# A change to a kernel

A Trainium2 kernel in raw Bass. Each change is traced through the code before it is run; then its result is given, and at the end why.

## The inputs

From the reference program:

~~~python
D_MODEL = 1024
BATCH = 1
SEQ = 256
DEPTH = 2
GRID_W = 64
CTX_LEN = 256
HEAD_DIM = 64
ATTN_SCALE = HEAD_DIM ** -0.5
BLOCK = 128
N_MIX_HEADS = D_MODEL // HEAD_DIM
A_HEADS = N_MIX_HEADS // 2
A_KV_HEADS = A_HEADS // 4
A_WINDOW = 128
B_HEADS = N_MIX_HEADS - A_HEADS
NA_KH_MAX = 8
NA_KW = 16
NA_QCOLS = 16
NA_KCOLS = 32
C_HEADS = D_MODEL // (2 * HEAD_DIM)
C_VDIM = 2 * HEAD_DIM
ROPE_THETA = 10000.0
ROPE_AXIS_DIM = HEAD_DIM // 2
FF_DIM = 256 * math.ceil(8 * D_MODEL / (3 * 256))
N_EXPERTS = 8
TOP_K = 2
EXPERT_FF = 7 * D_MODEL // 2
LN_EPS = 1e-5
N_EVEN = (DEPTH + 1) // 2
N_ODD = DEPTH // 2
DN_ALPHA = (2 * DEPTH) ** 0.25
DN_BETA = (8 * DEPTH) ** -0.25
MASK_VALUE = -1e30
A_Q = A_HEADS * HEAD_DIM
A_KV = A_KV_HEADS * HEAD_DIM
B_W = B_HEADS * HEAD_DIM
AB_SPLITS = [A_Q, A_Q + A_KV, A_Q + 2 * A_KV, A_Q + 2 * A_KV + B_W, A_Q + 2 * A_KV + 2 * B_W]
AB_IN = A_Q + 2 * A_KV + 3 * B_W
AB_OUT = A_Q + B_W
C_QK = C_HEADS * 2 * HEAD_DIM
~~~

The reference program's inputs, by name, type and shape:

~~~text
x: float32 [1, 256, 1024]
c: float32 [1, 1024]
ctx: float32 [1, 256, 1024]
c_ctx: float32 [1024]
w_mod: float32 [2, 1024, 6144]
b_mod: float32 [2, 6144]
ln_g: float32 [2, 2, 1024]
ln_b: float32 [2, 2, 1024]
w_in_ab: float32 [1, 1024, 2304]
w_out_ab: float32 [1, 1024, 1024]
sink_a: float32 [1, 8]
rpb_b: float32 [1, 8, 15, 31]
w_in_c: float32 [1, 1024, 3072]
w_out_c: float32 [1, 1024, 1024]
lam_c: float32 [1, 4, 64]
subln_c: float32 [1, 128]
w_ffn_up: float32 [1, 1024, 5632]
w_ffn_down: float32 [1, 2816, 1024]
w_router: float32 [1, 1024, 8]
w_exp_up: float32 [1, 8, 1024, 7168]
w_exp_down: float32 [1, 8, 3584, 1024]
~~~

## The kernel

This version passes the check below. Parts that the changes do not touch are left out, as marked.

~~~python
import math
from contextlib import ExitStack
import numpy as np
import concourse.bass as bass
from concourse import mybir
F32 = mybir.dt.float32
F32R = mybir.dt.float32r
U32 = mybir.dt.uint32
I32 = mybir.dt.int32
ALU = mybir.AluOpType
ACT = mybir.ActivationFunctionType
AX = mybir.AxisListType
P = 128
D = 1024
KT = D // P
SEQ = 256
CTX = 256
BLK = 4
TOK = BLK * P
DEPTH = 2
HD = 64
GRID_W = 64
# ... lines 23 to 27 left out
KH_MAX = 8
NKW = 16
# ... lines 30 to 35 stand in the diff
EPS = 1e-5
ALPHA = (2 * DEPTH) ** 0.25
SCALE = HD ** -0.5
MASK = -1e30 / SCALE
LAM_INIT = 0.8 - 0.6 * math.exp(-0.3)
# ... lines 41 to 47 stand in the diff
DR = 2 * ROWS - 1
DC = 2 * NKW - 1
ZL = 2 * GRID_W - 1
C_ID, C_ROT, C_MA, C_MB, C_COS, C_SIN, C_IOTA, C_ADD = 0, 128, 256, 768, 832, 1088, 1344, 1352
C_ALL = 1354
# ... lines 53 to 56 left out
NC = NE * PARTS
# ... lines 58 to 77 left out
    col = (np.arange(P) % GRID_W)[:, None]
# ... lines 79 to 82 left out
    half = HD // 2
# ... lines 84 to 115 left out
def trunk(nc, x, ctx_in, vecs, consts, item_consts, w_mod, ln_g, ln_b, w_in_ab, w_out_ab, sink_a, rpb, w_in_c,
          w_out_c, lam_c, subln, w_up, w_down, w_router, w_eup, w_edown, out):
    ctx = ExitStack()
    with ctx:
        base = 16512
        def sb(name, shape, dt, off):
            return nc.alloc_sbuf_tensor_at(name, shape, dt, offset=base + off)
        def sem(name):
            return ctx.enter_context(nc.semaphore(name))
        K = 1024
        X = sb("X", [P, BLK, D], F32, 0)
        HH = sb("HH", [P, KT, TOK], F32R, 16 * K)
        HL = sb("HL", [P, KT, TOK], F32R, 32 * K)
        ROWS_AT = sb("ROWS_AT", [P, KT, TOK], F32, 32 * K)
        RAW = sb("RAW", [P, RING, CW], F32, 48 * K)
        WH = sb("WH", [P, 2, CW], F32R, 80 * K)
        WL = sb("WL", [P, 2, CW], F32R, 96 * K)
        CN = sb("CN", [P, C_ALL], F32, 112 * K)
# ... lines 134 to 140 stand in the diff
        LAMP = sb("LAMP", [P, 4 * HD], F32, o); o += 1024
        SUBC = sb("SUBC", [P, 1], F32, o); o += 32
        SM = sb("SM", [P, 384], F32, o); o += 1536
        IDX = sb("IDX", [P, 8], U32, o); o += 32
        R0 = 125 * K
        assert o <= R0, o
        F = sb("F", [P, KT, TOK], F32, R0)
# ... lines 148 to 153 left out
        S = sb("S", [P, 2, 4, 512], F32, R0 + 58 * K)
        PT = sb("PT", [P, 2, 512], F32, R0 + 74 * K)
        PT0 = sb("PT0", [P, 4, 512], F32, R0 + 74 * K)
# ... lines 157 to 166 stand in the diff
        TMP = sb("TMP", [P, 512], F32, R0 + 80 * K)
        WR = sb("WR", [P, KT, NE], F32, R0 + 81 * K + 1024)
# ... lines 169 to 191 left out
        GATE3 = sb("GATE3", [P, D], F32, 16 * K)
        TMP3 = sb("TMP3", [P, 512], F32, 20 * K)
# ... lines 194 to 212 left out
        ACC = [sb(f"ACC{i}", [P, 512], F32, at) for i, at in enumerate((108 * K, 110 * K, R0 + 82624, o))]
# ... lines 214 to 216 left out
        SU = lambda g: SM[:, 32 + (g % 2) * 4:36 + (g % 2) * 4]
# ... lines 218 to 224 left out
        ST6 = SM[:, 96:144].rearrange("p (b s) -> p b s", b=4)
        MV = SM[:, 144:152].rearrange("p (b s) -> p b s", b=4)
        SV = SM[:, 152:156]
        SQ = SM[:, 156:160]
        RS = SM[:, 160:164]
        NMR = SM[:, 164:168]
# ... lines 231 to 242 left out
        PS = ctx.enter_context(nc.psum_tensor("PS", [P, 8, 512], F32))
        fbias = nc.dram_tensor("bias_rows", [B_HEADS * DR, GRID_W, ZL], F32, kind="Internal").ap()
        ident = CN[:, C_ID:C_ID + P]
        def mod_row(n):
            return ROWS_AT[:, n % 2 * 4:n % 2 * 4 + 4, TOK - P:TOK]
        chunks = []
# ... lines 249 to 253 left out
        for n0 in (0, 256, 512, 768, 1024, 1280, 1536):
# ... lines 255 to 257 left out
        C_OUT0 = len(chunks)
        for nh in range(2):
            for kh in range(2):
                move_chunk(w_out_ab[0], nh * 512, kh)
        C_UP = len(chunks)
        for st in range(FT // 2):
# ... lines 264 to 271 stand in the diff
            stat_chunk(wc, i * 256)
        for nh in range(2):
# ... lines 274 to 276 left out
        for nh in range(2):
            for kh in range(2):
                move_chunk(w_out_c[0], nh * 512, kh)
        C_MOE = len(chunks)
        loads = []
# ... lines 282 to 288 stand in the diff
        assert m_next == DEPTH * N_MOD
        pos = {("mod", m): m for m in range(2 * MOD_PRE)}
        pos.update({key: 2 * MOD_PRE + i for i, key in enumerate(loads)})
        def raw(kind, c):
            return RAW[:, pos[kind, c] % RING, :]
# ... lines 294 to 301 stand in the diff
        s_wr = sem("router_weights_landed")
# ... lines 303 to 305 left out
        s_modused = sem("mod_chunk_used")
# ... lines 307 to 312 stand in the diff
        s_modrow = sem("mod_row_copied")
        s_modcol = sem("mod_columns_in_psum")
        s_modc = sem("mod_columns_ready")
# ... lines 316 to 320 left out
        s_hps = sem("h_transposed")
        s_hf = sem("h_modulated")
        s_hr = sem("h_split")
# ... lines 324 to 326 left out
        s_rope = sem("rope_done")
# ... lines 328 to 346 left out
        s_gate = sem("gate_rows_ready")
        s_lnr = sem("norm_rows_landed")
        s_lnr3 = sem("last_norm_rows_landed")
        s_yps = sem("sublayer_out_in_psum")
        s_yread = sem("sublayer_out_read")
        s_var = sem("variance_ready")
        s_std = sem("deviation_ready")
        s_rs = sem("norm_scale_ready")
        s_xh = sem("normalised_block")
        s_ln = sem("norm_block_done")
        s_up = sem("up_in_psum")
        s_silg = sem("ffn_silu_done")
        s_mul = sem("ffn_product_done")
        s_gh = sem("ffn_hi_ready")
        s_gl = sem("ffn_lo_ready")
        s_dn = sem("ffn_down_chunk_done")
        s_cm = sem("item_constants_landed")
# ... lines 364 to 405 left out
        s_lame = sem("lambda_exp_done")
# ... lines 407 to 413 stand in the diff
        def n_keys(l, b):
            return CTX if l == 0 and b < 2 else TOK
# ... lines 416 to 419 left out
        def turn1_bank(q, half):
            return ((0, 1), (6, 7))[q][half]
        def osb1(q):
# ... lines 423 to 433 stand in the diff
            if g < 2:
# ... lines 435 to 477 left out
        used = []
        t, kh_n, y_n = 0, 0, 0
        for l in range(2):
# ... lines 481 to 484 left out
            for nh in range(2):
                kh_n += 1
                y_n += len(ln_blocks(2 * l))
# ... lines 488 to 494 stand in the diff
            slot = q % MRING
# ... lines 496 to 508 left out
        def count_load(eng):
            eng.wait_ge(s_tab, 1)
# ... lines 511 to 517 stand in the diff
                sp.dma_start(raw("mod", m), w_mod[l, nb, kh]).then_inc(landed("mod", m)[0], 16)
            for c in range(2 * MOD_PRE):
                if c >= RING:
                    sp.wait_ge(s_modused, c - RING + 1)
                load_mod(c)
            order_of = {v: k for k, v in pos.items()}
            for what, c in loads:
                before, cb = order_of[pos[what, c] - RING]
                sp.wait_ge(s_lo if before == "weight" else s_modused, cb + 1)
# ... lines 527 to 552 left out
        def _(gp):
# ... lines 554 to 579 left out
            for p in range(3):
# ... lines 581 to 584 left out
                gp.dma_start(LNR[:, 0, :], ln_g[p // 2, p % 2].partition_broadcast(P)).then_inc(s_lnr, 16)
                gp.dma_start(LNR[:, 1, :], ln_b[p // 2, p % 2].partition_broadcast(P)).then_inc(s_lnr, 16)
# ... lines 587 to 590 left out
        def _(pe):
            mm = nc.tensor.matmul
            def mm3(ps, ah, al, bh, bl, start, stop):
# ... lines 594 to 601 stand in the diff
                    at = (n % NB_MOD * 4 + j) * 2
                    last = mm(PS[:, bank, at:at + 2], mod_row(n)[:, j, :], CN[:, C_ADD:C_ADD + 2],
                              start=True, stop=True)
                return last
            def mod_half(n, kh, bank):
                pe.wait_ge(*landed("mod", 2 * n + kh))
                w = kview("m", raw("mod", 2 * n + kh))
                for k in range(4):
                    last = mm(PS[k * LANE:(k + 1) * LANE, bank, :], ST[:, kh * 4 + k, :], w[:, k, :],
                              start=(kh == 0), stop=(kh == 1))
                last.then_inc(s_modused, 1)
            def mod_rows(n0, n1, bank):
                for n in range(n0, n1):
                    if n - n0 >= 2:
                        pe.wait_ge(s_modrow, n - 1)
                    for kh in range(2):
                        mod_half(n, kh, n % 2)
# ... lines 619 to 628 stand in the diff
            def h_phase(h):
                bs = ln_blocks(h) if h == 3 else (0, 1, 2, 3)
                if h == 0:
                    pe.wait_ge(s_x, 64)
                    pe.wait_ge(s_modc, 1)
                else:
# ... lines 635 to 655 stand in the diff
                return c % 2
            def rope(l, i, tiles):
                for n, tt, j in rope_tiles(l, i):
                    pe.wait_ge(s_qdr, tiles)
                    if n >= 2:
                        pe.wait_ge(s_rope, n - 1)
                    mm(PS[:, 6 + n % 2, 0:SEQ], CN[:, C_ROT:C_ROT + P], tt[:, j, CTX:TOK],
                       start=True, stop=True).then_inc(s_rps, 1)
            def project(l):
# ... lines 665 to 672 left out
                def standing(w, cols, toks):
# ... lines 674 to 680 stand in the diff
                    return fill
                def plain(n0):
# ... lines 683 to 834 left out
                turn_block(1)
# ... lines 836 to 847 stand in the diff
                            tk = slice(b * P, (b + 1) * P)
# ... lines 849 to 852 left out
                            if kh == 1:
                                last.then_inc(s_yps, 1)
                        if kh == 0:
# ... lines 856 to 895 stand in the diff
                pe.wait_ge(s_wr, 16)
                pe.wait_ge(s_cm, 16)
                for i in range(2):
                    for k in range(KT):
                        last = mm(PS[:, i, 0:NE], F[:, k, (2 + i) * P:(3 + i) * P], WR[:, k, :],
# ... lines 901 to 932 left out
            def experts():
# ... lines 934 to 1095 left out
                pe.wait_ge(s_gev, n_it * KT + KT)
                pe.wait_ge(s_y, n_it * 10 + 10)
                gates(3)
                pe.wait_ge(s_gate, 12)
                scatter(0, 6)
                scatter(1, 7)
            h_phase(0)
# ... lines 1103 to 1113 stand in the diff
            h_phase(3)
# ... lines 1115 to 1117 left out
        def _(act):
            fn = nc.scalar.activation
            done = [0]
            def split(upto):
                for c in range(done[0], min(upto, C_MOE)):
# ... lines 1123 to 1129 stand in the diff
                fn(ST[:, :, s], VT[:, 96 + 8 * s:104 + 8 * s], ACT.Silu).then_inc(s_silu, 1)
            def mod_row_out(n, bank):
                act.wait_ge(s_modused, 2 * n + 2)
                fn(mod_row(n), PS[:, bank, :].rearrange("p (j q) -> p j q", j=4), ACT.Copy)\
                    .then_inc(s_modrow, 1)
            for n in range(MOD_PRE):
                mod_row_out(n, n % 2)
            act.wait_ge(s_lam, 1)
# ... lines 1138 to 1146 stand in the diff
                        last = fn(F[:, dt, lo:lo + 256], PS[:, dt % 4, lo:lo + 256], ACT.Identity,
                                  bias=MODC[:, l, seg * 8 + dt, s:s + 1],
                                  scale=MODC[:, l, (seg + 1) * 8 + dt, s:s + 1])
                    last.then_inc(s_hf, 1)
# ... lines 1151 to 1245 left out
            def gates(p):
                n = (0, 4, 8, 10)[p]
                for s in ((0, 1) if p < 2 else (1,)):
# ... lines 1249 to 1274 stand in the diff
                else:
# ... lines 1276 to 1287 stand in the diff
                for j in range(2):
                    act.wait_ge(s_up, 4 * st + j + 1)
                    if st >= 1:
                        act.wait_ge(s_mul, 2 * st - 1 + j)
# ... lines 1292 to 1312 stand in the diff
                act.wait_ge(s_gx, i + 1)
                fn(EV[:, 1:2], EV[:, 0:1], ACT.Exp).then_inc(s_ge, 1)
            act.wait_ge(*used[C_MOE - 1])
            def gathered(i, dt):
                act.wait_ge(s_gat, i * KT + (dt + 1))
                ps = PS[:, 7 if dt % 2 == 0 else 1, 0:SLOTS]
                shift, scale = MODC[:, 1, 24 + dt, 0:1], MODC[:, 1, 32 + dt, 0:1]
# ... lines 1320 to 1429 left out
        def _(dve):
# ... lines 1431 to 1435 left out
            def link(ins):
                ins.then_inc(chain_sem[0], 1)
                chain[0] += 1
                dve.wait_ge(chain_sem[0], term[0] + chain[0])
# ... lines 1440 to 1450 stand in the diff
            prod = SM[:, 240:368].rearrange("p (a c) -> p a c", a=2)
            link(v.tensor_tensor(prod, lp[:, :, 0, :], lp[:, :, 1, :], ALU.mult))
            v.reduce_sum(LT[:, 0:2], prod, AX.X).then_inc(s_lam, 1)
            link(v.tensor_scalar(SUBC[:, :], SUBC[:, :], 1.0 - LAM_INIT, None, ALU.mult))
            for l in range(DEPTH):
                for seg in (1, 4):
                    at = VT[:, l * 48 + seg * 8:l * 48 + seg * 8 + 8]
                    link(v.tensor_scalar(at, at, 1.0, None, ALU.add))
            mod_batches = [0]
            def mod_columns(n0, n1, bank):
                mod_batches[0] += 1
                dve.wait_ge(s_modcol, mod_batches[0])
                l, nb = divmod(n0, NB_MOD)
                nb, ne = nb * 4, (nb + n1 - n0) * 4
                ps = PS[:, bank, nb * 2:ne * 2].rearrange("p (n s) -> p n s", s=2)
                v.tensor_tensor(MODC[:, l, nb:ne, :], ps, VT[:, l * 48 + nb:l * 48 + ne].unsqueeze(2)
                                .to_broadcast([P, ne - nb, 2]), ALU.add).then_inc(s_modc, 1)
# ... lines 1468 to 1471 left out
            def mask_biases():
                dve.wait_ge(s_bl, 16 * ROWS * ROWS)
                for b in range(2):
# ... lines 1475 to 1497 stand in the diff
                dve.wait_ge(s_zero, 1)
                def front(gi, b, g):
                    nk = n_keys(0, b)
# ... lines 1501 to 1555 left out
                for i, (b, g) in enumerate(gs):
# ... lines 1557 to 1560 left out
                    if 1 <= i <= MOD_ATT:
                        n = MOD_PRE + i - 1
                        mod_columns(n, n + 1, 6)
# ... lines 1564 to 1569 stand in the diff
                    for j in range(4):
# ... lines 1571 to 1627 left out
                mean_squares(1)
# ... lines 1629 to 1657 stand in the diff
                dve.wait_ge(*((s_lnr3, 32) if p == 3 else (s_lnr, 32 * (p + 1))))
                for i, b in enumerate(bs):
                    xb = X[:, b, :]
                    dve.wait_ge(s_xh, ln_before[p] + i + 1)
# ... lines 1662 to 1676 stand in the diff
                if l == 0:
# ... lines 1678 to 1680 left out
                c0 = C_OUT0 if l == 0 else C_OUT1
# ... lines 1682 to 1716 stand in the diff
                link(v.tensor_copy(LG, PS[:, i, 0:NE]))
# ... lines 1718 to 1720 left out
                v.tensor_tensor(EV[:, 0:1], M8[:, 1:2], M8[:, 0:1], ALU.subtract).then_inc(s_gx, 1)
# ... lines 1722 to 1893 left out
def kernel(**inputs):
    import concourse.bacc as bacc
# ... lines 1896 to 1902 stand in the diff
    given["consts"] = shape_constants()
# ... lines 1904 to 1906 left out
    for name in INPUTS:
        a = given[name]
        arrays["in_" + name] = a
        args.append(nc.dram_tensor("in_" + name, a.shape, mybir.dt.from_np(a.dtype), kind="ExternalInput").ap())
    args.append(nc.dram_tensor("out_0", (1, SEQ, D), F32, kind="ExternalOutput").ap())
    trunk(nc, *args)
    return run_bass_kernel_spmd(nc, [arrays], core_ids=[0]).results[0]["out_0"]
~~~

## The check

Each version is built for the chip and then run in the instruction-level simulator with its race detector on. The run must end, and the outputs must be finite and agree with the reference within bounds. A version can fail by a data race, a semaphore race, a deadlock, NaN or inf, wrong values, a read of memory that it has not written, or a refusal by the build. The simulator fills memory that was never written with NaN and refuses most reads of bytes that still belong to an earlier tile. The race detector takes semaphore waits and drains, with what follows from them, as order. Queue order serves between TensorE's matmuls and transposes, except in the row-tile case below; on another engine it does not order a compute instruction's write after an earlier compute instruction's read, whatever the distance. It also counts as data races, when nothing orders them, two engines on one PSUM bank and 32-partition quadrant, reads included; two matmuls from different row tiles of one tiling mode into one bank and quadrant; and two Pool instructions in which different Q7 cores both read or both write the same 16 partitions, the cores being counted from each operand's start partition. A wait on an engine's compute instruction covers its earlier compute instructions. Most reads of SBUF or PSUM bytes last written under another tensor's name are refused, padding included.

## Change 1, to the kernel above

~~~diff
--- before.py
+++ after.py
@@ -30,6 +30,7 @@
 WINDOW = 128
 FF = 2816
 FT = FF // P
+DU = 1 + (FT - 2) // 4
 NE = 8
 EFF = 3584
 EFT = EFF // P
@@ -41,7 +42,7 @@
 CW = 2048
 NB_MOD = 6 * D // 512
 N_MOD = NB_MOD * 2
-MOD_PRE, MOD_ATT, MOD_GAP = 4, 13, (4, 3)
+MOD_PRE, MOD_ATT, MOD_DOWN = 4, 13, (5, 2)
 LANE = 32
 RING = 4
 MRING = 7
@@ -134,7 +135,7 @@
         o = 112 * K + 5440
         assert 4 * C_ALL <= 5440
         ZERO = sb("ZERO", [P, 512], F32, o); o += 2048
-        VT = sb("VT", [P, 112], F32, o); o += 448
+        VT = sb("VT", [P, 160], F32, o); o += 640
         ST = sb("ST", [P, KT, LANE], F32, o); o += 1024
         MODC = sb("MODC", [P, DEPTH, 48, 2], F32, o); o += 768
         SINK = sb("SINK", [P, A_HEADS], F32, o); o += 32
@@ -157,10 +158,11 @@
         OSB = sb("OSB", [P, D], F32, R0 + 78 * K)
         OSBX = sb("OSBX", [P, D], F32, R0 + 52 * K)
         VR = sb("VR", [112, P], F32, R0 + 62 * K)
+        VRN = sb("VRN", [48, P], F32, R0 + 62 * K + 512)
         ZP = sb("ZP", [B_HEADS * DR, ZL + 1], F32, R0 + 64 * K)
         GT = sb("GT", [P, FT, TOK], F32, R0)
-        GH = sb("GH", [P, 2, 2, TOK], F32R, R0 + 44 * K)
-        GL = sb("GL", [P, 2, 2, TOK], F32R, R0 + 52 * K)
+        GH = sb("GH", [P, 2, 4, TOK], F32R, R0 + 44 * K)
+        GL = sb("GL", [P, 2, 4, TOK], F32R, 16 * K)
         T = sb("T", [P, 2, 512], F32, R0 + 60 * K)
         GATE = sb("GATE", [P, 2, D], F32, R0 + 64 * K)
         LNR = sb("LNR", [P, 2, D], F32, R0 + 72 * K)
@@ -264,8 +266,10 @@
             stat_chunk(w_up[0], st * 256)
             stat_chunk(w_up[0], FF + st * 256)
         C_DN = len(chunks)
-        for j in range(FT // 2):
-            chunks.append(("d", w_down[0][j * 256:(j + 1) * 256, :].rearrange("(k p) n -> p k n", p=P)))
+        units = [(nh, u, 2 if u == 0 else 4, 0 if u == 0 else 4 * u - 2) for nh in range(2) for u in range(DU)]
+        for nh, u, nk, k0 in units:
+            rows = w_down[0][k0 * P:(k0 + nk) * P, nh * 512:(nh + 1) * 512]
+            chunks.append(("h" if u == 0 else "m", rows.rearrange("(k p) n -> p k n", p=P)))
         C_IN1 = len(chunks)
         wc = w_in_c[0]
         for i in range(8):
@@ -282,7 +286,7 @@
         m_next = 2 * MOD_PRE
         for c in range(C_MOE):
             loads.append(("weight", c))
-            rows_here = {C_OUT0: MOD_ATT, C_UP: MOD_GAP[0], C_IN1: MOD_GAP[1]}.get(c, 0)
+            rows_here = {C_OUT0: MOD_ATT, C_DN + DU + 2: 1, C_DN + DU + 3: 1}.get(c, int(C_DN < c <= C_DN + MOD_DOWN[0]))
             for _ in range(2 * rows_here):
                 loads.append(("mod", m_next))
                 m_next += 1
@@ -294,8 +298,10 @@
         def landed(kind, c):
             return s_landed[pos[kind, c] % RING], 16 * (pos[kind, c] // RING + 1)
         def kview(kind, t):
-            k = {"s": 8, "m": 4, "d": 2}[kind]
-            return t.rearrange("p (k n) -> p k n", k=k)
+            k = {"s": 8, "m": 4, "h": 2}[kind]
+            return t[:, 0:CW // 2 if kind == "h" else CW].rearrange("p (k n) -> p k n", k=k)
+        def width(c):
+            return CW // 2 if chunks[c][0] == "h" else CW
         s_const = sem("constants_landed")
         s_x = sem("x_landed")
         s_small = sem("small_inputs_landed")
@@ -307,6 +313,7 @@
         s_hi = sem("weights_hi_ready")
         s_lo = sem("weights_lo_ready")
         s_khalf = sem("first_contraction_half_used")
+        s_fold = sem("norm_rows_folded")
         s_vt = sem("vectors_transposed")
         s_vtc = sem("vectors_copied")
         s_silu = sem("silu_c_ready")
@@ -407,7 +414,7 @@
         s_dve = sem("vector_chain")
         groups = [[(b, g) for b in range(4) for g in range(4)], [(b, g) for b in (2, 3) for g in range(4)]]
         NG0 = len(groups[0])
-        assert MOD_ATT <= NG0 - 3 and MOD_PRE + MOD_ATT + sum(MOD_GAP) == DEPTH * NB_MOD
+        assert MOD_ATT <= NG0 - 3 and MOD_PRE + MOD_ATT + sum(MOD_DOWN) == DEPTH * NB_MOD
         g_base = [0, NG0]
         pt_base = [0, 4 * NG0]
         NPT = 4 * NG0 + 2 * len(groups[1])
@@ -423,11 +430,22 @@
             return OSB if q == 0 else OSBX
         def ln_blocks(p):
             return (0, 1, 2, 3) if p < 2 else (2, 3)
+        h_before = [0, KT, 3 * KT, 5 * KT, 6 * KT]
         ln_before = [0, 4, 8, 10, 12]
         y_read = [0, 8, 16, 20]
         y_before = [0, 8, 8, 12]
         NT0 = 4 + 1 + 4 + 4 + 4 + 4
         NT1 = 8 + 8 + 8
+        def half_place(half, dt):
+            return (0, 4, 1, 5)[dt // 2] + 2 * half, dt % 2 * 2 * P
+        def gate_bank(p, s, half):
+            return (0 if p == 1 else 4) + s * 2 + half
+        def down_hi(i):
+            return GH[:, i % 2, :, :]
+        def down_lo(i):
+            return GH[:, 0, 2:4, :] if i == 0 else GL[:, i % 2, :, :]
+        def y_bank(p, nh, b):
+            return ((1 - nh) if p == 1 else nh) * 4 + b
         def head_of(l, g, j):
             if l == 1:
                 return 2 * g + j // 2, j % 2, 2 * g + j // 2
@@ -488,7 +506,7 @@
                 used += [(s_khalf, kh_n), (s_yps, y_n)]
             if l == 0:
                 used += [(s_up, 2 * i + 2) for i in range(FT)]
-                used += [(s_dn, j + 1 + (j == FT // 2 - 1)) for j in range(FT // 2)]
+                used += [(s_dn, nh * (DU + 3) + u + 1 + 3 * (u == DU - 1)) for nh, u, _, _ in units]
         assert len(used) == C_MOE and t == NT0 + NT1
         block = ctx.enter_context(nc.Block())
         def expert_raw(q):
@@ -511,7 +529,8 @@
             return eng.value_load(TAB[0:1, 0:1], min_val=2, max_val=NE)
         @block.sync
         def _(sp):
-            sp.dma_start(VR[:, :], vecs).then_inc(s_const, 16)
+            sp.dma_start(VR[:, :], vecs[0:112, :]).then_inc(s_const, 16)
+            sp.dma_start(VRN[:, :], vecs[112:160, :]).then_inc(s_const, 16)
             sp.dma_start(CN[:, :], consts).then_inc(s_const, 16)
             def load_mod(m):
                 l, nb, kh = m // N_MOD, m // 2 % NB_MOD, m % 2
@@ -594,8 +613,9 @@
                 mm(ps, ah, bh, start=start, stop=False)
                 mm(ps, ah, bl, start=False, stop=False)
                 return mm(ps, al, bh, start=False, stop=stop)
-            pe.wait_ge(s_const, 32)
-            nc.tensor.transpose(PS[:, 7, 0:112], VR[:, :], CN[0:112, C_ID:C_ID + 112]).then_inc(s_vt, 1)
+            pe.wait_ge(s_const, 48)
+            nc.tensor.transpose(PS[:, 7, 0:112], VR[:, :], CN[0:112, C_ID:C_ID + 112])
+            nc.tensor.transpose(PS[:, 7, 112:160], VRN[:, :], CN[0:48, C_ID:C_ID + 48]).then_inc(s_vt, 1)
             def mod_columns(n, bank):
                 pe.wait_ge(s_modrow, n + 1)
                 for j in range(4):
@@ -619,10 +639,6 @@
                     if n > n0:
                         mod_columns(n - 1, bank)
                 mod_columns(n1 - 1, bank).then_inc(s_modcol, 1)
-            def mod_gap(p):
-                pe.wait_ge(s_yread, 8 * p + 4)
-                n0 = MOD_PRE + MOD_ATT + sum(MOD_GAP[:p])
-                mod_rows(n0, n0 + MOD_GAP[p], 3)
             pe.wait_ge(s_silu, 2)
             pe.wait_ge(s_stz, 1)
             mod_rows(0, MOD_PRE, 2)
@@ -635,21 +651,31 @@
                     pe.wait_ge(s_ln, ln_before[h])
                 for dt in range(KT):
                     if dt >= 4:
-                        pe.wait_ge(s_hf, 8 * h + dt - 3)
-                    if dt == 3 and h in (1, 2):
-                        pe.wait_ge(s_modc, 1 + MOD_ATT + h)
+                        pe.wait_ge(s_hf, h_before[h] + dt - 3)
                     for b in bs:
                         last = nc.tensor.transpose(PS[:, dt % 4, b * P:(b + 1) * P],
                                                    X[:, b, dt * P:(dt + 1) * P], ident)
                     last.then_inc(s_hps, 1)
+            def h_halves(h):
+                for half in range(2):
+                    for j in range(2):
+                        b = 2 * half + j
+                        pe.wait_ge(s_xh, ln_before[h - 1] + b + 1)
+                        if j == 0:
+                            pe.wait_ge(s_yread, y_read[h - 1] + 4 + 2 * half + 2)
+                        for dt in range(KT):
+                            bank, at = half_place(half, dt)
+                            last = nc.tensor.transpose(PS[:, bank, at + j * P:at + (j + 1) * P],
+                                                       X[:, b, dt * P:(dt + 1) * P], ident)
+                            if j == 1:
+                                last.then_inc(s_hps, 1)
             def gates(p):
                 l, seg = p // 2, 2 if p % 2 == 0 else 5
                 for s, st in ((0, 1), (1, 0)) if l == 0 else ((1, 0),):
                     for half in range(2):
                         for j in range(4):
                             col = MODC[:, l, seg * 8 + half * 4 + j, st:st + 1].to_broadcast([P, P])
-                            last = mm(PS[:, 4 + s * 2 + half, j * P:(j + 1) * P], col, ident,
-                                      start=True, stop=True)
+                            last = nc.tensor.transpose(PS[:, gate_bank(p, s, half), j * P:(j + 1) * P], col, ident)
                         last.then_inc(s_gps, 1)
             def split_ready(c):
                 pe.wait_ge(s_lo, c + 1)
@@ -674,7 +700,10 @@
                     def fill(ps):
                         for k in range(KT):
                             if t[0] == t0:
-                                pe.wait_ge(s_hr, 16 * l + k + 1)
+                                if l == 0:
+                                    pe.wait_ge(s_hr, k + 1)
+                                elif k % 2 == 0:
+                                    pe.wait_ge(s_hr, 2 * KT + KT // 2 + k // 2 + 1)
                             last = mm3(ps, cols(WH, w, k), cols(WL, w, k), HH[:, k, toks], HL[:, k, toks],
                                        k == 0, k == KT - 1)
                         return last
@@ -836,12 +865,11 @@
             def project_out(l):
                 c = C_OUT0 if l == 0 else C_OUT1
                 pe.wait_ge(s_otr, 16 if l == 0 else 20)
+                pe.wait_ge(s_modc, 1 + MOD_ATT + 2 * l)
                 gates(2 * l)
                 for nh in range(2):
                     if nh == 1:
                         pe.wait_ge(s_gate, 4 if l == 0 else 10)
-                        if l == 0:
-                            pe.wait_ge(s_modc, 1 + MOD_ATT)
                     for kh in range(2):
                         w = split_ready(c)
                         for b in ln_blocks(2 * l):
@@ -856,40 +884,67 @@
                             last.then_inc(s_khalf, 1)
                         c += 1
             def ffn():
-                pe.wait_ge(s_hf, 16)
-                gates(1)
                 c = C_UP
                 for st in range(FT // 2):
                     if st == 1:
-                        pe.wait_ge(s_gate, 8)
+                        pe.wait_ge(s_hf, h_before[2])
                     if st >= 2:
                         pe.wait_ge(s_mul, 2 * (st - 1))
                     for gu in range(2):
                         w = split_ready(c)
                         for j in range(2):
                             for k in range(KT):
-                                if (st, gu, j) == (0, 0, 0):
-                                    pe.wait_ge(s_hr, 8 + k + 1)
+                                if (st, gu, j) == (0, 0, 0) and k % 2 == 0:
+                                    pe.wait_ge(s_hr, KT + KT // 2 + k // 2 + 1)
+                                    if k == 0:
+                                        pe.wait_ge(s_hf, h_before[1] + KT)
                                 last = mm3(PS[:, st % 2 * 4 + gu * 2 + j, :],
                                            kview("s", WH[:, w, :])[:, k, j * P:(j + 1) * P],
                                            kview("s", WL[:, w, :])[:, k, j * P:(j + 1) * P],
                                            HH[:, k, :], HL[:, k, :], k == 0, k == KT - 1)
                             last.then_inc(s_up, 1)
                         c += 1
-                pe.wait_ge(s_mul, FT)
-                for j in range(FT // 2):
+                pe.wait_ge(s_mul, FT - 2)
+                for i, (nh, u, nk, k0) in enumerate(units):
                     w = split_ready(c)
-                    pe.wait_ge(s_gl, j + 1)
-                    for nh in range(2):
-                        for b in range(BLK):
-                            tk = slice(b * P, (b + 1) * P)
-                            for k in range(2):
-                                last = mm3(PS[:, nh * 4 + b, :], GH[:, j % 2, k, tk], GL[:, j % 2, k, tk],
-                                           kview("d", WH[:, w, :])[:, k, nh * 512:(nh + 1) * 512],
-                                           kview("d", WL[:, w, :])[:, k, nh * 512:(nh + 1) * 512],
-                                           j == 0 and k == 0, j == FT // 2 - 1 and k == 1)
-                        if nh == 1 or j == FT // 2 - 1:
+                    pe.wait_ge(s_gl, i + 1)
+                    if i == DU:
+                        pe.wait_ge(s_gate, 8)
+                        pe.wait_ge(s_modc, 2 + MOD_ATT)
+                    kind = chunks[c][0]
+                    for b in range(BLK):
+                        tk = slice(b * P, (b + 1) * P)
+                        for k in range(nk):
+                            last = mm3(PS[:, y_bank(1, nh, b), :], down_hi(i)[:, k, tk], down_lo(i)[:, k, tk],
+                                       kview(kind, WH[:, w, :])[:, k, :], kview(kind, WL[:, w, :])[:, k, :],
+                                       u == 0 and k == 0, u == DU - 1 and k == nk - 1)
+                        if u == DU - 1:
                             last.then_inc(s_dn, 1)
+                    if u < DU - 1:
+                        last.then_inc(s_dn, 1)
+                    if i == 0:
+                        pe.wait_ge(s_mul, FT)
+                        gates(1)
+                    if 1 <= i <= MOD_DOWN[0]:
+                        n = MOD_PRE + MOD_ATT + i - 1
+                        pe.wait_ge(s_gate, 8)
+                        if i >= 3:
+                            pe.wait_ge(s_modrow, n - 1)
+                        for kh in range(2):
+                            mod_half(n, kh, i % 2)
+                        if i >= 2:
+                            mod_columns(n - 1, 2)
+                        if i == MOD_DOWN[0]:
+                            mod_columns(n, 2).then_inc(s_modcol, 1)
+                    if DU + 2 <= i < DU + 2 + MOD_DOWN[1]:
+                        n = DEPTH * NB_MOD - MOD_DOWN[1] + i - DU - 2
+                        pe.wait_ge(s_yread, y_read[1] + 3)
+                        for kh in range(2):
+                            mod_half(n, kh, 4 + n % 2)
+                    if DU + 3 <= i < DU + 3 + MOD_DOWN[1]:
+                        last = mod_columns(DEPTH * NB_MOD - MOD_DOWN[1] + i - DU - 3, 6)
+                        if i == DU + 2 + MOD_DOWN[1]:
+                            last.then_inc(s_modcol, 1)
                     c += 1
             def router():
                 pe.wait_ge(s_hf, 32)
@@ -1103,11 +1158,9 @@
             project(0)
             attention0()
             project_out(0)
-            mod_gap(0)
-            h_phase(1)
+            h_halves(1)
             ffn()
-            mod_gap(1)
-            h_phase(2)
+            h_halves(2)
             project(1)
             attention1()
             project_out(1)
@@ -1123,7 +1176,7 @@
                     act.wait_ge(*landed("weight", c))
                     if c >= 2:
                         act.wait_ge(*used[c - 2])
-                    fn(WH[:, c % 2, :], raw("weight", c), ACT.Copy).then_inc(s_hi, 1)
+                    fn(WH[:, c % 2, 0:width(c)], raw("weight", c)[:, 0:width(c)], ACT.Copy).then_inc(s_hi, 1)
                     done[0] = c + 1
             act.wait_ge(s_vtc, 1)
             for s in range(2):
@@ -1138,9 +1191,9 @@
             fn(LT[:, 2:4], LT[:, 0:2], ACT.Exp).then_inc(s_lame, 1)
             def h_phase(h):
                 l, seg = h // 2, 3 * (h % 2)
-                act.wait_ge(s_modc, {0: 1, 1: 1 + MOD_ATT, 2: 1 + MOD_ATT, 3: 3 + MOD_ATT}[h])
+                act.wait_ge(s_modc, 1 if h == 0 else 3 + MOD_ATT)
                 for dt in range(KT):
-                    act.wait_ge(s_hps, 8 * h + dt + 1)
+                    act.wait_ge(s_hps, h_before[h] + dt + 1)
                     for s, lo in ((1, 0), (0, CTX)):
                         if h == 3 and s == 1:
                             continue
@@ -1249,26 +1302,46 @@
                     for half in range(2):
                         act.wait_ge(s_gps, n + 1)
                         dst = GATE3 if p == 3 else GATE[:, s, :]
-                        fn(dst[:, half * 512:(half + 1) * 512], PS[:, 4 + s * 2 + half, :], ACT.Copy)\
+                        fn(dst[:, half * 512:(half + 1) * 512], PS[:, gate_bank(p, s, half), :], ACT.Copy)\
                             .then_inc(s_gate, 1)
                         n += 1
+            def root_table():
+                fn(SM[:, 247:248], CN[:, C_IOTA:C_IOTA + 1], ACT.Sqrt)
+            def norm_halves(p):
+                h = p + 1
+                l, seg = h // 2, 3 * (h % 2)
+                act.wait_ge(s_fold, 1)
+                def block(b):
+                    act.wait_ge(s_var, 4 * p + b + 1)
+                    fn(SQ[:, b:b + 1], SV[:, b:b + 1], ACT.Sqrt).then_inc(s_std, 1)
+                    act.wait_ge(s_rs, 4 * p + b + 1)
+                    fn(X[:, b, :], X[:, b, :], ACT.Identity, bias=NMR[:, b:b + 1], scale=RS[:, b:b + 1])\
+                        .then_inc(s_xh, 1)
+                def modulate(half, dts):
+                    for dt in dts:
+                        act.wait_ge(s_hps, h_before[h] + half * KT + dt // 2 * 2 + 2)
+                        bank, at = half_place(half, dt)
+                        fn(F[:, dt, half * CTX:(half + 1) * CTX], PS[:, bank, at:at + CTX], ACT.Identity,
+                           bias=MODC[:, l, seg * 8 + dt, 1 - half:2 - half],
+                           scale=MODC[:, l, (seg + 1) * 8 + dt, 1 - half:2 - half]).then_inc(s_hf, 1)
+                block(0)
+                block(1)
+                block(2)
+                modulate(0, range(0, 4))
+                block(3)
+                modulate(0, range(4, KT))
+                modulate(1, range(KT))
             def norm(p):
-                if p < 2:
-                    n0 = MOD_PRE + MOD_ATT + sum(MOD_GAP[:p])
-                    for n in range(n0, n0 + MOD_GAP[p] - 1):
-                        mod_row_out(n, n % 2)
-                act.wait_ge(s_var, p + 1)
+                act.wait_ge(s_var, 6 + p + 1)
                 n = len(ln_blocks(p))
                 fn(SQ[:, 0:n], SV[:, 0:n], ACT.Sqrt).then_inc(s_std, 1)
-                act.wait_ge(s_rs, p + 1)
+                act.wait_ge(s_rs, 6 + p + 1)
                 for i, b in enumerate(ln_blocks(p)):
                     fn(X[:, b, :], X[:, b, :], ACT.Identity, bias=NMR[:, i:i + 1], scale=RS[:, i:i + 1])\
                         .then_inc(s_xh, 1)
-                if p < 2:
-                    n0 += MOD_GAP[p] - 1
-                    mod_row_out(n0, n0 % 2)
             def mixer(l):
-                h_phase(2 * l)
+                if l == 0:
+                    h_phase(0)
                 project(l)
                 if l == 0:
                     attention0()
@@ -1276,12 +1349,20 @@
                     attention1()
                 gates(2 * l)
                 c0 = C_OUT0 if l == 0 else C_OUT1
+                if l == 0:
+                    root_table()
                 split(c0 + 5)
-                norm(2 * l)
+                if l == 1:
+                    norm(2)
             split(2)
             mixer(0)
-            h_phase(1)
-            gates(1)
+            norm_halves(0)
+            def product_hi(i):
+                nh, u, nk, k0 = units[i]
+                if i >= 2:
+                    act.wait_ge(*used[C_DN + i - 2])
+                act.wait_ge(s_mul, min(k0 + nk, FT))
+                fn(down_hi(i)[:, 0:nk, :], GT[:, k0:k0 + nk, :], ACT.Copy).then_inc(s_gh, 1)
             for st in range(FT // 2):
                 cg = C_UP + 2 * st
                 split(cg + 2)
@@ -1292,21 +1373,23 @@
                     fn(T[:, j, :], PS[:, st % 2 * 4 + j, :], ACT.Silu).then_inc(s_silg, 1)
                     if j == 0:
                         split(cg + 3)
-                if st < FT // 2 - 1:
-                    split(cg + 4)
-            split(C_DN + 2)
-            def product_hi(j):
-                if j >= 2:
-                    act.wait_ge(s_dn, j - 1)
-                act.wait_ge(s_mul, 2 * j + 2)
-                fn(GH[:, j % 2, :, :], GT[:, 2 * j:2 * j + 2, :], ACT.Copy).then_inc(s_gh, 1)
-            product_hi(0)
-            product_hi(1)
-            for j in range(FT // 2):
-                split(min(C_DN + j + 3, C_IN1 + 1))
-                if j + 2 < FT // 2:
-                    product_hi(j + 2)
-            norm(1)
+                split(cg + 4)
+                if st == 3:
+                    for i in range(2):
+                        product_hi(i)
+            for i in range(len(units)):
+                if i == 0:
+                    gates(1)
+                if 1 <= i <= MOD_DOWN[0]:
+                    mod_row_out(MOD_PRE + MOD_ATT + i - 1, i % 2)
+                if DU + 2 <= i < DU + 2 + MOD_DOWN[1]:
+                    n = DEPTH * NB_MOD - MOD_DOWN[1] + i - DU - 2
+                    mod_row_out(n, 4 + n % 2)
+                split(min(C_DN + i + 3, C_IN1 + 1))
+                if i + 2 < len(units):
+                    product_hi(i + 2)
+            root_table()
+            norm_halves(1)
             mixer(1)
             h_phase(3)
             for i in range(2):
@@ -1440,11 +1523,12 @@
             def split(upto):
                 for c in range(done[0], min(upto, C_MOE)):
                     dve.wait_ge(s_hi, c + 1)
-                    v.tensor_tensor(WL[:, c % 2, :], raw("weight", c), WH[:, c % 2, :].bitcast(F32),
+                    n = width(c)
+                    v.tensor_tensor(WL[:, c % 2, 0:n], raw("weight", c)[:, 0:n], WH[:, c % 2, 0:n].bitcast(F32),
                                     ALU.subtract).then_inc(s_lo, 1)
                     done[0] = c + 1
             dve.wait_ge(s_vt, 1)
-            v.tensor_copy(VT[:, :], PS[:, 7, 0:112]).then_inc(s_vtc, 1)
+            v.tensor_copy(VT[:, :], PS[:, 7, 0:160]).then_inc(s_vtc, 1)
             dve.wait_ge(s_vtc, 1)
             dve.wait_ge(s_small, 48)
             lp = LAMP[:, :].rearrange("p (a b c) -> p a b c", a=2, b=2)
@@ -1475,23 +1559,46 @@
                     rows = BIAS[:, b, :, :].rearrange("p h (r c) -> p (h r) c", r=ROWS)
                     mask = CN[:, C_MB:C_MB + GRID_W].unsqueeze(1).to_broadcast([P, B_HEADS * ROWS, GRID_W])
                     link(v.scalar_tensor_tensor(rows, rows, 1.0 / SCALE, mask, ALU.mult, ALU.add))
+            def fold(l, seg, j):
+                g, b = (VT[:, 112 + 8 * (2 * j + r):120 + 8 * (2 * j + r)].unsqueeze(2).to_broadcast([P, KT, 2])
+                        for r in range(2))
+                shift, scale = (MODC[:, l, 8 * (seg + r):8 * (seg + r + 1), :] for r in range(2))
+                tmp = SM[:, 368:384].rearrange("p (k s) -> p k s", s=2)
+                link(v.tensor_tensor(tmp, scale, b, ALU.mult))
+                link(v.tensor_tensor(shift, shift, tmp, ALU.add))
+                return v.tensor_tensor(scale, scale, g, ALU.mult)
+            def h_halves(h):
+                for half in range(2):
+                    toks = slice(half * CTX, (half + 1) * CTX)
+                    for k in range(0, KT, 2):
+                        dve.wait_ge(s_hf, h_before[h] + half * KT + k + 2)
+                        link(v.tensor_copy(HH[:, k:k + 2, toks], F[:, k:k + 2, toks]))
+                        v.tensor_tensor(HL[:, k:k + 2, toks], F[:, k:k + 2, toks],
+                                        HH[:, k:k + 2, toks].bitcast(F32), ALU.subtract).then_inc(s_hr, 1)
+            def spread(p, b):
+                xb = X[:, b, :]
+                dve.wait_ge(s_lnr, 32 * (p + 1))
+                dve.wait_ge(s_hps, h_before[p + 2])
+                link(v.tensor_tensor(xb, xb, LNR[:, 0, :], ALU.mult))
+                v.tensor_tensor(xb, xb, LNR[:, 1, :], ALU.add).then_inc(s_ln, 1)
             def h_phase(h):
                 toks = slice(0, TOK)
                 for dt in range(KT):
-                    dve.wait_ge(s_hf, 8 * h + dt + 1)
+                    dve.wait_ge(s_hf, h_before[h] + dt + 1)
                     link(v.tensor_copy(HH[:, dt, toks], F[:, dt, toks]))
                     v.tensor_tensor(HL[:, dt, toks], F[:, dt, toks], HH[:, dt, toks].bitcast(F32),
                                     ALU.subtract).then_inc(s_hr, 1)
             def rope(l, i):
                 cos, sin = CN[:, C_COS:C_COS + SEQ], CN[:, C_SIN:C_SIN + SEQ]
+                turned = OSB if l == 0 else OSBX
                 for n, tt, j in rope_tiles(l, i):
                     t = tt[:, j, CTX:TOK]
                     dve.wait_ge(s_rps, n + 1)
                     if n >= 1:
                         dve.wait_ge(s_rope, n)
-                    link(v.tensor_tensor(OSB[:, 0:SEQ], PS[:, 6 + n % 2, 0:SEQ], sin, ALU.mult))
+                    link(v.tensor_tensor(turned[:, 0:SEQ], PS[:, 6 + n % 2, 0:SEQ], sin, ALU.mult))
                     link(v.tensor_tensor(t, t, cos, ALU.mult))
-                    v.tensor_tensor(t, t, OSB[:, 0:SEQ], ALU.add).then_inc(s_rope, 1)
+                    v.tensor_tensor(t, t, turned[:, 0:SEQ], ALU.add).then_inc(s_rope, 1)
             def attention0():
                 gs = groups[0]
                 n_sink = [0]
@@ -1564,6 +1671,9 @@
                     if i + 1 < len(gs):
                         normalise(i + 1)
                 block_lo(NG0 - 1)
+                dve.wait_ge(s_modc, 1 + MOD_ATT)
+                fold(0, 3, 0)
+                fold(1, 0, 1).then_inc(s_fold, 1)
             def attention1():
                 def front(i):
                     gi = NG0 + i
@@ -1629,29 +1739,48 @@
                 block_scale(1)
                 block_lo(1)
             def residual(p, nh):
+                dve.wait_ge(s_gate, (4, 8, 10, 12)[p])
+                for b in ln_blocks(p):
+                    residual_block(p, nh, b)
+            def residual_block(p, nh, b):
                 bs = ln_blocks(p)
-                dve.wait_ge(s_gate, (4, 8, 10, 12)[p])
-                for i, b in enumerate(bs):
-                    half = slice(nh * 512, (nh + 1) * 512)
-                    if p == 1:
-                        dve.wait_ge(s_dn, FT // 2 + nh)
-                    elif p < 3:
-                        dve.wait_ge(s_yps, y_before[p] + nh * len(bs) + i + 1)
-                    y = ACC[i * 2 + nh][:, :] if p == 3 else PS[:, nh * 4 + b, :]
-                    gate = GATE3[:, half] if p == 3 else GATE[:, b // 2, half]
-                    tmp = TMP3 if p == 3 else TMP
-                    link(v.tensor_tensor(tmp[:, :], y, gate, ALU.mult))
-                    v.scalar_tensor_tensor(X[:, b, half], X[:, b, half], ALPHA, tmp[:, :],
-                                           ALU.mult, ALU.add).then_inc(s_yread, 1)
-                    dve.wait_ge(s_yread, y_read[p] + nh * len(bs) + i + 1)
-                    link(v.bn_stats(ST6[:, i, nh * 6:nh * 6 + 6], X[:, b, half]))
+                i = bs.index(b)
+                half = slice(nh * 512, (nh + 1) * 512)
+                if p == 1:
+                    dve.wait_ge(s_dn, nh * (DU + 3) + DU + b)
+                elif p < 3:
+                    dve.wait_ge(s_yps, y_before[p] + nh * len(bs) + i + 1)
+                y = ACC[i * 2 + nh][:, :] if p == 3 else PS[:, y_bank(p, nh, b), :]
+                gate = GATE3[:, half] if p == 3 else GATE[:, b // 2, half]
+                tmp = TMP3 if p == 3 else TMP
+                link(v.tensor_tensor(tmp[:, :], y, gate, ALU.mult))
+                v.scalar_tensor_tensor(X[:, b, half], X[:, b, half], ALPHA, tmp[:, :],
+                                       ALU.mult, ALU.add).then_inc(s_yread, 1)
+                dve.wait_ge(s_yread, y_read[p] + nh * len(bs) + i + 1)
+                link(v.bn_stats(ST6[:, i, nh * 6:nh * 6 + 6], X[:, b, half]))
+            def norm_halves(p):
+                def variance(b):
+                    link(v.bn_aggr(MV[:, b, :], ST6[:, b, :]))
+                    v.tensor_scalar(SV[:, b:b + 1], MV[:, b, 1:2], EPS, None, ALU.add).then_inc(s_var, 1)
+                def scale(b):
+                    dve.wait_ge(s_std, 4 * p + b + 1)
+                    link(v.reciprocal(RS[:, b:b + 1], SQ[:, b:b + 1]))
+                    v.scalar_tensor_tensor(NMR[:, b:b + 1], MV[:, b, 0:1], -1.0, RS[:, b:b + 1], ALU.mult, ALU.mult)\
+                        .then_inc(s_rs, 1)
+                for b in range(BLK):
+                    residual_block(p, 1, b)
+                    if b >= 1:
+                        scale(b - 1)
+                    variance(b)
+                scale(BLK - 1)
+                h_halves(p + 1)
             def norm(p):
                 bs = ln_blocks(p)
                 for i, b in enumerate(bs):
                     link(v.bn_aggr(MV[:, i, :], ST6[:, i, :]))
                 n = len(bs)
                 v.tensor_scalar(SV[:, 0:n], MV[:, 0:n, 1], EPS, None, ALU.add).then_inc(s_var, 1)
-                dve.wait_ge(s_std, p + 1)
+                dve.wait_ge(s_std, 6 + p + 1)
                 link(v.reciprocal(RS[:, 0:n], SQ[:, 0:n]))
                 v.scalar_tensor_tensor(NMR[:, 0:n], MV[:, 0:n, 0], -1.0, RS[:, 0:n], ALU.mult, ALU.mult)\
                     .then_inc(s_rs, 1)
@@ -1662,15 +1791,15 @@
                     rows = LNR3 if p == 3 else LNR
                     link(v.tensor_tensor(xb, xb, rows[:, 0, :], ALU.mult))
                     v.tensor_tensor(xb, xb, rows[:, 1, :], ALU.add).then_inc(s_ln, 1)
-                if p < 2:
-                    n0 = MOD_PRE + MOD_ATT + sum(MOD_GAP[:p])
-                    mod_columns(n0, n0 + MOD_GAP[p], 3)
             def mixer(l):
-                h_phase(2 * l)
+                if l == 0:
+                    h_phase(0)
                 for i, (c, _) in enumerate(projection(l)):
                     split(c + 2)
                     if i >= 1:
                         rope(l, i - 1)
+                    if l == 1 and 2 <= i < 2 + BLK:
+                        spread(1, i - 2)
                     if l == 0 and i == 5:
                         mask_biases()
                 dve.wait_ge(s_rope, N_ROPE0 if l == 0 else N_ROPE)
@@ -1682,35 +1811,50 @@
                 split(c0 + 4)
                 residual(2 * l, 0)
                 split(c0 + 5)
-                residual(2 * l, 1)
-                norm(2 * l)
+                if l == 0:
+                    norm_halves(0)
+                else:
+                    residual(2, 1)
+                    norm(2)
+            def product_lo(i):
+                nh, u, nk, k0 = units[i]
+                dve.wait_ge(s_gh, i + 1)
+                if i == 1:
+                    dve.wait_ge(s_up, 2 * FT)
+                v.tensor_tensor(down_lo(i)[:, 0:nk, :], GT[:, k0:k0 + nk, :], down_hi(i)[:, 0:nk, :].bitcast(F32),
+                                ALU.subtract).then_inc(s_gl, 1)
             split(2)
             mixer(0)
-            h_phase(1)
             for st in range(FT // 2):
                 cg = C_UP + 2 * st
                 split(cg + 3)
                 for j in range(2):
-                    if j == 1 and st < FT // 2 - 1:
+                    if j == 1:
                         split(cg + 4)
                     dve.wait_ge(s_silg, 2 * st + j + 1)
                     dve.wait_ge(s_up, 4 * st + 3 + j)
                     v.tensor_tensor(GT[:, 2 * st + j, :], T[:, j, :], PS[:, st % 2 * 4 + 2 + j, :],
                                     ALU.mult).then_inc(s_mul, 1)
-            split(C_DN + 2)
-            def product_lo(j):
-                dve.wait_ge(s_gh, j + 1)
-                v.tensor_tensor(GL[:, j % 2, :, :], GT[:, 2 * j:2 * j + 2, :], GH[:, j % 2, :, :].bitcast(F32),
-                                ALU.subtract).then_inc(s_gl, 1)
-            product_lo(0)
+                if 1 <= st <= BLK:
+                    spread(0, st - 1)
+                if st == 5:
+                    dve.wait_ge(s_mul, 2 * st + 2)
+                    product_lo(0)
             product_lo(1)
-            for j in range(FT // 2):
-                split(min(C_DN + j + 3, C_IN1 + 1))
-                if j + 2 < FT // 2:
-                    product_lo(j + 2)
-            residual(1, 0)
-            residual(1, 1)
-            norm(1)
+            for i in range(len(units)):
+                split(min(C_DN + i + 3, C_IN1 + 1))
+                if i + 2 < len(units):
+                    product_lo(i + 2)
+                if i == MOD_DOWN[0] - 1:
+                    n = MOD_PRE + MOD_ATT
+                    mod_columns(n, n + MOD_DOWN[0], 2)
+                if i == DU:
+                    dve.wait_ge(s_ln, 4)
+                    residual(1, 0)
+                if i == DU + 3:
+                    n = DEPTH * NB_MOD
+                    mod_columns(n - MOD_DOWN[1], n, 6)
+            norm_halves(1)
             mixer(1)
             for i in range(2):
                 dve.wait_ge(s_lg, i + 1)
@@ -1896,7 +2040,9 @@
     from concourse.bass_utils import run_bass_kernel_spmd
     given = {k: np.ascontiguousarray(v) for k, v in inputs.items()}
     given["vecs"] = np.concatenate([given["b_mod"].reshape(-1, P), given["c"].reshape(-1, P),
-                                    given["c_ctx"].reshape(-1, P)], axis=0)
+                                    given["c_ctx"].reshape(-1, P)]
+                                   + [given[n][l, j].reshape(-1, P) for l, j in ((0, 0), (0, 1), (1, 0))
+                                      for n in ("ln_g", "ln_b")], axis=0)
     given["w_mod"] = in_chunks(given["w_mod"].reshape(DEPTH, 2, 4, P, NB_MOD, 512), (0, 4, 1, 3, 2, 5))
     given["w_exp_up"] = in_chunks(given["w_exp_up"].reshape(NE, 2, 4, P, 2, EFF // 512, 512), (0, 4, 5, 1, 3, 2, 6))
     given["w_exp_down"] = in_chunks(given["w_exp_down"].reshape(NE, EFF // 512, 4, P, 2, 512), (0, 4, 1, 3, 2, 5))
~~~

### Trace

1. Hunks in order.
   - Constants: DU, MOD_DOWN.
   - SBUF: VT grows 192 bytes, VRN is new, GH grows to 4 tiles per slot, GL moves to 16K.
   - Down chunks become 12 units, with new load places and a half-width kind "h".
   - s_fold, h_before, half_place, gate_bank and y_bank are new, and the `used` entries for s_dn change.
   - PE: split transposes, h_halves, gates by transpose, new ffn, mod rows inside it.
   - ACT and DVE: norm_halves, fold, spread, residual_block, a new rope scratch.
   - Host: vecs grows to 160 rows.

2. Units. FT=22 gives DU=1+20//4=6. u=0 covers tiles 0-1, u=1 covers 2-5, u=5 covers 18-21. There are 12 units. s_dn gains 5 from u=0..4 and 4 from u=5, so 9 per nh. `used` gives nh*9+u+1, plus 3 at the end: 9 and 18. The residual waits nh*9+6+b, so 6..9 and 15..18. The counts agree.

3. Does GL over HH destroy operands still in use? `product_lo(1)` waits `s_up, 2 * FT` = 44, the last up matmul. product_lo(0) writes GH[:,0,2:4], and product_hi(2) overwrites that only after used[C_DN]. Later slots wait on unit i-2. In h=2, HH is rewritten after s_dn 18. Closed.

4. PSUM in ffn. Down nh=0 takes banks 4-7 after s_mul 20 (st=9 read out). Gates take 0-3 after s_mul 22. Mod rows use banks 0/1 and columns bank 2, after s_gate 8. Unit 6 opens banks 0-3 after s_gate 8 and s_modc 15. Rows 22 and 23 use banks 4, 5 and 6 after s_yread 11, when nh=0 blocks 0-2 have been read. No two engines meet in a bank here.

5. Can the mod rows deadlock? PE at i=5 waits for row 21. ACT copies it at its i=5, past split(C_DN+7), whose newest chunk needs used[C_DN+4] and the ring slot of row 20's second chunk, used by PE at i=4. DVE at i=4 waits s_modcol 15, which PE gives at i=5 from s_lo and s_gl supplied at DVE i=3. At i=9 DVE waits s_modcol 16 from PE i=10, whose s_gl 11 came at DVE i=8. ACT row 22 needs s_modused 46, given at PE i=8. No cycle.

6. Fold. VT rows 112.. hold g, b for (0,0), (0,1), (1,0). fold(0,3,0) takes 112/120 and fold(1,0,1) takes 128/136. shift + scale*b, then scale*g, is the composed affine. The +1 on b_mod is already in scale. It runs after s_modc 14, rows 0-16. MODC layer 1 columns 0-15 come from rows 12-15. Correct.

7. norm_halves. s_var, s_std and s_rs rise by 4 for p=0 and 4 for p=1, then stand at 9 for p=2, matching `6 + p + 1`. DVE scale(b) waits on ACT block(b), and ACT modulate(0,0..3) waits s_hps 12, which needs s_xh 2 and s_yread 6 only. spread waits s_hps 24 or 40 before changing X, so every transpose has read it. Closed.

8. h_halves banks. Half 0 uses 0,4,1,5 and half 1 uses 2,6,3,7. For p=0 and p=1 those are the y banks of blocks 0,1 and 2,3. s_yread 6 and 8 past the base cover them. ffn's first tile waits s_hr 13..16, out of 8+8. Layer 1 waits s_hr 21..24, out of 24. At its first wait, half 1 may still be in ACT's hands in banks 6, 3 and 7; the bank of the first projection tile is decided in lines left out.

9. Scratch. Layer-1 rope moves from OSB (R0+78K, inside LNR's 72-80K) to OSBX at R0+52K. That overlaps GH slot 1, whose last reader has passed s_dn 18. The waits before the LNR reloads are in lines left out.

10. s_hf is now larger. By h_before it is 8 after h=0, 24 after h=1, 40 after h=2 and 48 after h=3. Which waits still hold old totals? h_phase uses h_before, as do ffn and DVE. The router does not: `pe.wait_ge(s_hf, 32)` stands unchanged as context. It was 4*8, the end of h=3. Now 32 is met at the end of half 0 of h=2.

11. Does something else order the router behind h=3? PE's h_phase(3) waits `s_hf, h_before[h] + dt - 3`; its last, dt=7, is 44. So F tiles dt=0..3 are covered. ACT writes F[:, 4..7, CTX:] with increments 45..48 after s_hps 45..48. The router's other printed waits are s_wr 16 and s_cm 16, landing counts of the router weights and item constants. Neither shows an order behind ACT's modulation.

12. The router then runs `mm(PS[:, i, 0:NE], F[:, k, (2 + i) * P:(3 + i) * P], WR[:, k, :], ...`. At i=0, k=4 it reads F[:,4,256:384], which ACT writes at increment 45 with no wait joining them. The matmul at i=0 also writes bank 0 while ACT may still read the dt=4 transpose there; i=1 does the same in bank 1 with dt=5. The Trainium skill on PSUM says two engines on one bank and quadrant raise a collision, with no arbitration by the hardware. No printed wait holds PE back behind these reads.

13. Could the left-out lines 1115 to 1117 after `h_phase(3)` close this? They are not printed, and the router's own wait was plainly its guard. The neighbours in ACT and DVE use h_before[3]=40 correctly.

14. Remaining: gates by transpose yield the same rows as the product with the identity. SBUF additions reach 127264 on the printed lines, under R0=128000. root_table writes SM column 247, where DVE's product was read before s_lam. No earlier fault shows.

15. Forecast: the unordered F read and the bank 0/1 overlap in the router, from the stale count 32, come first. They hold on any schedule, since order is missing rather than merely tight. Stale F values could follow, but the detector should report the race.

Verdict before the run: it fails with a data race (chance of passing: 6 in 100).

### Result

The version failed with a data race.

~~~text
PsumBankConflict: PSUM bank conflict (core 0): PE WRITE(PS) and the earlier Activation READ(PS) both use PSUM bank 0, partitions 0-31, and nothing orders them: the earlier instruction is Activation instruction #478 and engine PE is only synchronized with Activation instructions through #477.
Prior Instruction I-10175 : ACT Activation wait:S[h_transposed]>=45 out=[dt.float32@F_66_set+2304:[[4096, 128], [1, 256]]] in=[dt.float32@PS_set+256:[[4096, 128], [1, 256]], dt.float32@MODC_60_set+152:[[192, 128], [1, 1]], dt.float32@MODC_60_set+168:[[192, 128], [1, 1]], 0] func=ActivationFunctionType.Identity  update:S[h_modulated]++1
Current Instruction I-6519 :  PE Matmult wait:S[item_constants_landed]>=16 out=[dt.float32@PS_set:[[4096, 128], [1, 8]]] in=[dt.float32@WR_88_set:[[64, 128], [1, 8]], dt.float32@F_66_set+256:[[4096, 128], [1, 128]]] start_tensor_calc=True stop_tensor_calc=False tile_size=(128, 128) tile_position=(0, 0) 
~~~

## Trying a fix

Steps 10 to 12 found it. Activation instruction #478 waits `h_transposed` >= 45, so it is dt=4 of `h_phase(3)`, the 45th `s_hf` increment; PE's `s_hf` order stops at 44, dt=3. The router matmul into bank 0 needs 48, which `h_before[4]` holds.

~~~diff
--- before.py
+++ after.py
@@ -948,5 +948,5 @@
                     c += 1
             def router():
-                pe.wait_ge(s_hf, 32)
+                pe.wait_ge(s_hf, h_before[4])
                 pe.wait_ge(s_wr, 16)
                 pe.wait_ge(s_cm, 16)
~~~

`h_before[4]` is 6 * KT = 48, and the increments are 8 + 16 + 16 + 8 = 48, so the wait can be met and covers ACT's last read of banks 0 to 3 and its last write of F. ACT's part of `h_phase(3)` needs only transposes already queued, so no cycle arises. The remaining risk is an old total of `s_hf`, `s_hr` or `s_xh` in the left-out expert lines, or wrong values. Chance of passing: 80 in 100.

The patched version passed the check.

The run confirms that waiting for 48 removes the reported conflict and that no other fault stops the check; it was not run on a chip. The patch cures the missing order. The reported matmul into bank 0 needs only 45, and bank 1 needs 46; 48 is needed because the router also reads F tile 7. ACT's part of `h_phase(3)` also waits for `s_modc` 16, which the down projection's second batch of mod columns supplies before that phase, so the extra wait still closes no cycle. It gives up no part of the change; PE only waits for the last four modulations of `h_phase(3)`, whose F tiles the router reads anyway. The old totals feared in left-out lines were a guess, and the run shows none that fails the check.

## Why change 1 failed

Two engines on one PSUM bank and 32-partition quadrant need an order between them, reads included; the check states this, and so does the Trainium skill on PSUM. Before the change, four phases of 8 increments made 32 the true end of `s_hf`, so the router's wait guarded both the banks and F. The new `norm_halves` raises `s_hf` 16 times in each of phases 1 and 2, so 32 is now reached within phase 2 and guards nothing of phase 3.

A chip would be exposed: the skill says such an overlap raises a collision error and colliding reads mostly return wrong data. Stale F reads could also corrupt the logits (not run).

The trace in hindsight. The forecast of a data race was right. Steps 10 to 12 decided it, and they hold. Step 13's doubt about the lines left out after `h_phase(3)` is settled, since the message shows no order there. Steps 8 and 9 left the first projection bank and the waits before the LNR reloads to unprinted lines; the patched version passes the check with one wait changed, so the simulator finds no fault there. The unordered reads of F tiles 4 to 7 in steps 11 and 12 are closed by the same wait.

To carry over. When a change alters how often a cumulative semaphore is incremented in some phases, recompute every wait on it, including literal totals in functions that the diff leaves alone, and check which later access each stale total was guarding.
